# Gated convolution layer with RMS norm, layer norm and output projection

A Trainium2 kernel in raw Bass, and a series of changes to it. Each change is traced through the code, then its result is given.

The kernel loads `x` and its transpose and splits the scaled activations and the weights into high and low parts. The tensor engine then projects them with three-term products into the four banks of `mm`. The scalar and vector engines compute gates, the causal convolution and normalisation, with the pool engine taking part of the sums, products and low parts. The output product is made of seven block products whose results are added onto the reloaded `x` and stored. Every hand-over between engines, and between instructions of one engine where one reads what the other wrote, is ordered by counted semaphores that instructions and loads raise when they complete, in places through a chain of waits.

## The inputs

The reference program's inputs, by name, type and shape:

~~~text
x: float32 [1, 1024, 1024]
norm_g: float32 [1, 1024]
a_w_in: float32 [1, 1024, 3072]
a_conv_w: float32 [1, 31, 1024]
a_conv_b: float32 [1, 1024]
a_ln_g: float32 [1, 1024]
a_ln_b: float32 [1, 1024]
a_w_out: float32 [1, 1024, 1024]
b_w_in: float32 [0, 1024, 4112]
b_f_bias: float32 [0, 16]
b_q_norm: float32 [0, 64]
b_k_norm: float32 [0, 64]
b_w_out: float32 [0, 1024, 1024]
c_w_in: float32 [0, 1024, 2048]
c_log_dt: float32 [0, 64]
c_a_re: float32 [0, 64, 64]
c_a_im: float32 [0, 64, 64]
c_b_re: float32 [0, 64, 64, 16]
c_b_im: float32 [0, 64, 64, 16]
c_c_re: float32 [0, 64, 16, 64]
c_c_im: float32 [0, 64, 16, 64]
c_d: float32 [0, 1024]
c_w_glu: float32 [0, 1024, 1024]
c_b_glu: float32 [0, 1024]
c_w_out: float32 [0, 1024, 1024]
~~~

## The kernel

This version passes the check below. Parts that the changes do not touch are left out, as marked.

~~~python
from contextlib import ExitStack
import concourse.bass as bass
from concourse import mybir
F32 = mybir.dt.float32
F32R = mybir.dt.float32r
ALU = mybir.AluOpType
ACT = mybir.ActivationFunctionType
P = 128
HALF = 512
RMS_EPS = 1e-6
LN_EPS = 1e-5
STAGES = [("ab", 0), ("ab", 1), ("ab", 2), ("ab", 3), ("ab", 4), ("ab", 5), ("ab", 6), ("ab", 7),
          ("g", 0), ("g", 1), ("g", 2), ("g", 3), ("g", 4), ("g", 5), ("g", 6), ("g", 7)]
POOL_TILES = (1, 4)
VECTOR_TILES = (0, 2, 3, 5, 6, 7)
CHAINS = ("odd", "before", "sum")
ROUNDS = [(chain, k) for k in range(1, 16) for chain in CHAINS if (chain, k) != ("before", 15)]
SUM_LAG = 2
LAGGED = [(chain, k - SUM_LAG * (chain == "sum")) for k in range(1, 16 + SUM_LAG) for chain in CHAINS
          if 0 < k - SUM_LAG * (chain == "sum") < 15 + (chain != "before")]
LAGGED.insert(LAGGED.index(("odd", 15)) + 2, ("y_odd", 0))
SHARED_TILE = 7
SHARED = [step for step in LAGGED if step[0] not in ("before", "y_odd")] + [("less", 0), ("y_odd", 0), ("y_even", 0)]
CONV_TRANSPOSES = {(9, 1): [(2, 0), (2, 1)],
# ... lines 25 to 29 left out
MID_TRANSPOSES = {(6, 1): [("conv", 0, 0), ("conv", 0, 1)],
                  (21, 1): [("conv", 7, 0), ("conv", 7, 1)]}
STATS_AT = {10: [0], 14: [1], 19: [2]}
MEAN_SPREAD_AT = {(22, 0, 3): 0, (22, 0, 7): 1}
RSTD_SPREAD_AT = {(22, 0, 7): 0, (22, 1, 2): 1}
POOL_SCALES = {0: (1, 3, 5, 7), 1: (1, 3)}
STEPS_BY = {2: (0, 0, 0), 3: (0, 0, 12), 4: (12, 12, 29), 5: (29, 35, 41),
# ... lines 37 to 41 left out
FIRSTS_BY = {2: (0, 3), 3: (0, 3), 4: (3, 3), 5: (3, 3),
# ... lines 43 to 47 left out
FIRST_AFTER = (0, 0, 0, 14, 14, 16, 35, 36, 38, 52, 53, 55, 74, 75, 77, 93, 94)
PRODUCTS_BY = {2: (0, 0), 3: (0, 0), 4: (0, 7), 5: (10, 14),
# ... lines 50 to 54 left out
W_LO_AT = {5: 0, 6: 0, 7: 4, 8: 11, 9: 17, 10: 24, 11: 30, 12: 38, 13: 44, 14: 47,
           15: 53, 16: 61, 17: 67, 18: 74, 19: 81, 20: 88, 21: 95, 22: 103, 23: 108}
BOTH_AT = ((0, 5), (0, 6), (11, 9), (24, 11), (38, 12), (47, 15), (61, 17), (74, 19))
HALF_ORDER = {0: (1, 0), 1: (1, 0), 4: (1, 0), 5: (1, 0)}
RAW_ORDER = ((0, 1), (0, 0), (1, 0))
ROW_ORDER = (4, 5, 6, 7, 0, 1, 2, 3)
ROWS_BEFORE = {2: (4,), 3: (5,), 4: (6,), 5: (7,)}
DIAGS_BEFORE = {5: (4, 5, 6), 6: (7,)}
SPREAD_AT = {1: (0, 4), 0: (3, 0, 3)}
CK = 4
V_SOURCE = ((0, 0), (4, 0), (0, 0), (4, 1), (4, 1), (0, 1), (4, 0))
V_SLOT = ((0, 0), (4, 0), (0, 1), (4, 1), (0, 0), (4, 0), (0, 1))
V_SUM = {2: 0, 5: 1, 4: 2, 6: 3}
W_OPS = [("lo", 0, 0), ("lo", 0, 1), ("lo", 1, 0), ("lo", 1, 1),
# ... lines 69 to 71 left out
W_OP = {op: n + 1 for n, op in enumerate(W_OPS)}
W_BY_VECTOR = {("+11", 4, 0): 1, ("+11", 4, 1): 2, ("lo", 3, 0): 3, ("lo", 3, 1): 4}
W_IN_A = (1, 2, 4, 6)
W_PAUSES = {("22-12", 2, 0): CK, ("lo", 2, 0): 2 * CK, ("21-", 3, 0): 4 * CK, ("12-11", 5, 0): 5 * CK, ("lo", 6, 0): 7 * CK}
CONTINUES = {3: 2, 4: 0, 6: 5}
ADDS = (("11",), ("11",), ("22",), ("21",), ("21", "12", "22"), ("22",), ("12",))
POSTS = [(b, part, q) for b in (1, 0, 2, 3, 4, 5, 6) for q in range(4 + (b == 6))
         for part in (("22", "12") if (b, q) == (5, 3) else ADDS[b])]
POST = {post: n + 1 for n, post in enumerate(POSTS)}
EARLIER_ADD = {(b, part, q): max([n for b2, part2, q2 in POSTS if (part2, q2) == (part, min(q, 3))
                                  for n in [POST[b2, part2, q2]] if n < POST[b, part, q]], default=None)
               for b, part, q in POSTS}
FIRST_PIECES = ((0, 0), (1, 0), (0, 1), (1, 1))
PIECES_BEFORE = {0: (0,), 1: (1,), 4: (2,), 5: (3,)}
FIRST_TERMS = ((0, 0, 0), (0, 0, 2), (1, 0, 0), (0, 0, 1), (1, 0, 1), (0, 1, 0), (1, 1, 0), (1, 0, 2),
               (0, 1, 2), (1, 1, 2), (0, 1, 1), (1, 1, 1))
WARM_UPS = 10
def gated_conv_layer(nc, x, x_t, w_in, w_out, per_channel, identity, out):
    T, D = x.shape
    NT, KC = T // P, D // P
    HT = (per_channel.shape[1] // KC - 4) // 2
    PAD = HT - 1
    NH = T // HALF
    TPH = HALF // P
    UNITS = [m for kind, j in STAGES for m in ([("b", j), ("a", j)] if kind == "ab" else [("g", j)])]
    NU = len(UNITS)
    PART = {"a": 0, "b": 1, "g": 2}
    Q = HALF // 2
    STEPS = [(j, *step) for j in VECTOR_TILES
             for step in (SHARED if j == SHARED_TILE else [*LAGGED, ("less", 0), ("y_even", 0)])]
    STEP = {step: n + 1 for n, step in enumerate(STEPS)}
    STEP_END = {j: STEP[j, "y_even", 0] for j in VECTOR_TILES}
    FIRSTS = [(j, chain) for j in VECTOR_TILES for chain in CHAINS if (j, chain) != (SHARED_TILE, "before")]
    FIRST = {first: n + 1 for n, first in enumerate(FIRSTS)}
    SUMS = [(j, *step) for j in POOL_TILES for step in [*ROUNDS, ("less", 0), ("y_odd", 0), ("y_even", 0)]]
    SUMS += [(SHARED_TILE, "before", k) for k in range(1, HT - 1)]
    SUM = {step: n + 1 for n, step in enumerate(SUMS)}
    SUM_END = {j: SUM[j, "y_even", 0] for j in POOL_TILES}
    PRODUCTS = [(j, chain, k) for j in POOL_TILES
                for chain, k in [*((chain, 0) for chain in CHAINS), *ROUNDS]]
    PRODUCTS += [(SHARED_TILE, "before", k) for k in range(HT - 1)]
    PRODUCT = {product: n + 1 for n, product in enumerate(PRODUCTS)}
    PRODUCT_END = {j: PRODUCT[j, "sum", HT - 1] for j in POOL_TILES}
    SLOTTED = [product for product in PRODUCTS if product[2] > 0 or product[0] == SHARED_TILE]
    SUM[SHARED_TILE, "before", 0] = SUM[SHARED_TILE, "before", 1]
    ctx = ExitStack()
    with ctx:
        def sb(name, shape, dt=F32, into=ctx):
            return into.enter_context(nc.sbuf_tensor(name, shape, dt))
        def sem(name):
            return ctx.enter_context(nc.semaphore(name))
# ... lines 123 to 159 left out
        acc = ctx.enter_context(nc.psum_tensor("acc", [P, 4, HALF], F32))
        mm = ctx.enter_context(nc.psum_tensor("mm", [P, 4, HALF], F32))
        chan_in = sem("chan_in")
        ident_in = sem("ident_in")
        table_ready = sem("table_ready")
        xt_in = [[sem(f"xt_in{h}{k}") for k in range(KC)] for h in range(NH)]
        x_in = [sem(f"x_in{t}") for t in range(NT)]
        raw_in = [sem(f"raw_in{i}") for i in range(2)]
        x_sq_in = [sem(f"x_sq_in{t}") for t in range(NT)]
        sumsq_ready = sem("sumsq_ready")
        ones_ready = sem("ones_ready")
        diag_ready = [sem(f"diag_ready{h}") for h in range(NH)]
        rms_all_ready = sem("rms_all_ready")
        hn_ready = sem("hn_ready")
        xlo_pool = sem("xlo_pool")
        exponent_ready = sem("exponent_ready")
        pads_ready = sem("pads_ready")
        ms_ready = sem("ms_ready")
        rms_ready = sem("rms_ready")
        norm_in = sem("norm_in")
        w_first_in = [sem(f"w_first_in{i}") for i in range(4)]
        w_first_hi = sem("w_first_hi")
        w_first_lo = sem("w_first_lo")
        xhi_raw = sem("xhi_raw")
        xlo_raw = sem("xlo_raw")
        sig_scaled = sem("sig_scaled")
        xhi_ready = sem("xhi_ready")
        rms_copied = sem("rms_copied")
        whi_ready = sem("whi_ready")
        w3lo_ready = sem("w3lo_ready")
        wlo_ready = sem("wlo_ready")
        unit_ready = {k: sem(f"{k}_ready") for k in "abg"}
# ... lines 192 to 225 left out
        def half_order(m):
            return HALF_ORDER.get(m, (0, 1))
        PASSES = [(0, 1), (1, 1), (0, 0), (1, 0), (2, 0), (3, 0), (2, 1), (3, 1)]
        PASSES += [(m, h) for m in range(4, NU) for h in half_order(m)]
        JOBS = []
# ... lines 231 to 234 left out
        TURN = {job: n % 4 for n, job in enumerate(JOBS)}
        LATE = [("unit", m, h) for m, h in PASSES if m >= NU - 2]
        for n, job in enumerate(LATE):
            TURN[job] = TURN[LATE[n % 2]]
        GATED = [("gated", k, h) for h in range(NH) for k in range(KC)]
        FREE = [bank for bank in range(4) if bank not in (TURN[LATE[0]], TURN[LATE[1]])]
        for n, job in enumerate(GATED):
            TURN[job] = FREE[n % 2]
        BANK, EARLIER, LAST = TURN, {}, {}
# ... lines 244 to 246 left out
        CONV_JOBS = [(j, h) for kind, j, h in JOBS if kind == "conv"]
        CT = {jh: n + 1 for n, jh in enumerate(CONV_JOBS)}
        CONV_ORDER = [j for j, h in CONV_JOBS if h == 0]
        DVE_SCALES = [(k, h) for h in range(NH) for k in range(KC) if k not in POOL_SCALES[h]]
        Z_COUNT = {(k, h): sum(len(POOL_SCALES[i]) for i in range(h)) + POOL_SCALES[h].index(k) + 1
                   for h in range(NH) for k in POOL_SCALES[h]}
        Z_COUNT.update({kh: n + 1 for n, kh in enumerate(DVE_SCALES)})
        LEFT = [BANK[LATE[2]], BANK[LATE[3]]]
        def y_half(k, h):
            return nat[:, k, :].rearrange("p (s n) -> p s n", s=2)[:, :, Q * h:Q * (h + 1)]
        def by_parity(columns):
            return columns.rearrange("p (s q) -> p s q", s=2)
        def y_part(j, parity):
            return nat[:, j, parity * HALF:(parity + 1) * HALF]
        def norm_spread(h, what):
            return acc[:, 2 * h + what, :]
        def rstd_row(h):
            return rows[:, 2 * h:2 * h + 2, :].rearrange("p t c -> p (t c)")
        def w_raw(which, i):
            if i == 0:
                return raw[:, "ba".index(which), :]
            return raw_late[:] if which == "b" else sig[:].rearrange("p s n -> p (s n)")
        def w_source(b, i):
            if b == 3:
                return spare[:, i, :]
            return w_raw("a" if b in W_IN_A else "b", i)
        def w_pair(b, i):
            return [part[:, 2 * i:2 * i + 2, :].rearrange("p k n -> p (k n)") for part in wb[b % 4]]
        def v_raw(b, k):
            k0, h = V_SOURCE[b]
            return sgate[:, k0 + k, half(h)]
        def v_pair(b, k):
            k0, h = V_SLOT[b]
            return x_hi[:, k0 + k, half(h)], x_lo[:, k0 + k, half(h)]
# ... lines 281 to 288 left out
        def continued(b, q):
            return CONTINUES.get(b) if (b, q) not in ((6, TPH - 1), (6, TPH)) else None
        def piece_columns(b, q):
            if b == 6 and q >= TPH - 1:
                return slice(HALF // 2 * (q - TPH + 1), HALF // 2 * (q - TPH + 2))
            return slice(0, HALF)
        def product_count(b, q):
            return TPH * b + q + 1
        def vsum_count(b, k):
            return CK * V_SUM[b] + k + 1
        def out_part(part, t, cols=slice(0, HALF)):
            row, n = TPH * (part[0] == "2") + t, int(part[1]) - 1
            return nat[:, row, n * HALF + cols.start:n * HALF + cols.stop]
        def bank(job):
            return mm[:, BANK[job], :]
        def release(job):
# ... lines 305 to 316 left out
            return v_ready, KC * h + n + 1
        def wait_bank(pe, job):
            if EARLIER[job]:
                pe.wait_ge(*release(EARLIER[job]))
        def arrival(j, h):
            return NH * j + 1 + half_order(UNITS.index(("a", j))).index(h)
        def col_order(h, k):
            return KC * (1 - h) + k
        def rms_count(t):
            return ROW_ORDER.index(t) + 1 if t >= TPH else TPH + 1
        def rms_spread(h):
            return acc[:, 3 - h, :]
        def first_columns(part):
            return slice(part * KC * P // 2, (part + 1) * KC * P // 2)
        def first_ks(part):
            return slice(part * KC // 2, (part + 1) * KC // 2)
        def nth(kind, m):
            return sum(k == kind for k, _ in UNITS[:m + 1])
        def chain_in(j, chain, k):
            lane, first = {"before": (0, k + 1), "odd": (1, k), "sum": (2, k)}[chain]
            return u[:, j % 4, lane, first:first + HALF]
        def tap(j, chain, k):
            return {"before": w_odd, "odd": w_even, "sum": w_sum}[chain][:, j, k:k + 1]
        def bias(j, chain):
            return {"before": 0.0, "odd": conv_b[:, j:j + 1], "sum": bias_twice[:, j:j + 1]}[chain]
        def chain_use(j, chain):
            return 3 * VECTOR_TILES.index(j) + CHAINS.index(chain)
        def chain_bank(j, chain):
            return acc[:, chain_use(j, chain) % 4, :]
        def last_step_on(j, chain):
            return STEP[(j, "odd", HT - 1) if chain == "odd" else (j, "less", 0) if chain == "sum" else (j, "y_even", 0)]
        def pool_sum(chain):
            return pool_before[:, 1:1 + HALF] if chain == "before" else pconv[:, 1 if chain == "odd" else 0, :]
        def terms(hi1, lo1, hi2, lo2):
            return ((hi1, hi2), (hi1, lo2), (lo1, hi2))
        def half(h):
            return slice(h * HALF, (h + 1) * HALF)
        def diag(h, i):
            return sgate[:, TPH * h + i, 0:P]
        def wait_lo(engine, h, k):
            engine.wait_ge(xlo_pool, col_order(h, k) + 1)
        block = ctx.enter_context(nc.Block())
        @block.sync
        def _(sp):
            def load_rows(t):
                sp.dma_start(sgate[:, t, :], x[t * P:(t + 1) * P, :]).then_inc(x_sq_in[t], 16)
            def load_columns(h, k):
                sp.dma_start(nat[:, k, half(h)], x_t[h, k]).then_inc(xt_in[h][k], 16)
            def load_weights(m):
                kind, j = UNITS[m]
                sp.dma_start(raw[:, m % 2, :], w_in[PART[kind], j]).then_inc(raw_in[m % 2], 16)
            def load_first_weights(i):
                m, part = FIRST_PIECES[i]
                kind, j = UNITS[m]
                cols = first_columns(part)
                sp.dma_start(raw[:, m, cols], w_in[PART[kind], j, :, cols]).then_inc(w_first_in[i], 16)
            for k in range(KC):
                for i in PIECES_BEFORE.get(k, ()):
                    load_first_weights(i)
                load_columns(1, k)
            sp.dma_start(chan[:, KC:], per_channel[:, KC:]).then_inc(chan_in, 16)
            sp.dma_start(ident[:], identity).then_inc(ident_in, 16)
            for k in range(KC):
                for t in ROWS_BEFORE.get(k, ()):
                    load_rows(t)
                load_columns(0, k)
                if k == 5:
                    sp.wait_ge(w_first_lo, 3)
                    load_weights(2)
            for t in range(TPH):
                load_rows(t)
                if t == 2:
# ... lines 389 to 396 left out
            def load_w_out(which, i, n, kp):
                sp.dma_start(w_raw(which, i).rearrange("p (k n) -> p k n", k=2),
                             w_out[n, 2 * kp + i]).then_inc(wo_in["ab".index(which)][i], 16)
            def load_x(h):
                for t in range(TPH * h, TPH * (h + 1)):
                    sp.wait_ge(actv_ready, KC + t + 1)
                    sp.dma_start(nat[:, t, :], x[t * P:(t + 1) * P, :]).then_inc(x_in[t], 16)
            def store(part, t, cols=slice(0, HALF)):
                row, n = TPH * (part[0] == "2") + t, int(part[1]) - 1
                sp.dma_start(out[row * P:(row + 1) * P, n * HALF + cols.start:n * HALF + cols.stop],
                             out_part(part, t, cols)).then_inc(y_out, 16)
# ... lines 408 to 452 left out
        def _(pe):
            def spread_rms(h):
                for i in range(TPH):
                    pe.wait_ge(diag_ready[h], i + 1)
                    ins = nc.tensor.matmul(rms_spread(h)[:, i * P:(i + 1) * P], ones[:], diag(h, i), start=True, stop=True)
                ins.then_inc(rms_all_ready, 1)
            def unit_terms(m, h, k):
                for i, (w, xx) in enumerate(terms(w_hi, w_lo, x_hi, x_lo)):
                    ins = nc.tensor.matmul(bank(("unit", m, h)), w[:, m % 3, k, :], xx[:, k, half(h)],
                                           start=(k == 0 and i == 0), stop=(k == KC - 1 and i == 2))
                if k == KC - 1:
                    ins.then_inc(unit_ready[UNITS[m][0]], 1)
            def raw_term(m, h, k, i):
                piece = FIRST_PIECES.index((m, k // (KC // 2))) + 1
                if i == 0:
                    if h == 1:
                        pe.wait_ge(w_first_hi, piece)
                    pe.wait_ge(xhi_raw, col_order(h, k) + 1)
                elif i == 1:
                    pe.wait_ge(xlo_raw, col_order(h, k) + 1)
                elif h == 1:
                    pe.wait_ge(w_first_lo, piece)
                w, xx = terms(w_hi, w_lo, x_hi, x_lo)[i]
                return nc.tensor.matmul(bank(("unit", m, h)), w[:, m, k, :], xx[:, k, half(h)],
                                        start=(k == 0 and i == 0), stop=(k == KC - 1 and i == 2))
            def project_raw(h):
                if h == 1:
                    for m, k, i in FIRST_TERMS:
                        raw_term(m, 1, k, i)
                for k in range(2 if h == 1 else 0, KC):
# ... lines 483 to 489 left out
            def transpose_middle(m, h):
                for _, j, of in MID_TRANSPOSES.get((m, h), ()):
                    transpose_conv(j, of)
            def project(m, h):
                if m == 3:
                    pe.wait_ge(w3lo_ready, 1)
                else:
                    pe.wait_ge(wlo_ready, max(m - 2, 1))
                wait_bank(pe, ("unit", m, h))
                for k in range(KC):
                    if k == KC // 2:
                        transpose_middle(m, h)
                    if (m, h) in ((2, 1), (4, 0)):
                        wait_lo(pe, h, k)
                    if (m, h, k) == SPREAD_AT[0]:
                        spread_rms(0)
# ... lines 506 to 510 left out
            def transpose_conv(j, h):
                wait_bank(pe, ("conv", j, h))
                if j in STEP_END:
                    pe.wait_ge(steps_done, STEP_END[j])
                else:
                    pe.wait_ge(sums_done, SUM_END[j])
                for i in range(TPH):
                    start = Q * h + P * (i % 2)
# ... lines 519 to 521 left out
            def spread_mean(h):
                pe.wait_ge(mv_ready, TPH * (h + 1))
                for i in range(TPH):
                    ins = nc.tensor.matmul(norm_spread(h, 0)[:, i * P:(i + 1) * P],
                                           mean_var[:, TPH * h + i, 0:1].to_broadcast([P, P]), ident[:],
                                           start=True, stop=True)
                ins.then_inc(mean_spread, 1)
            def spread_rstd(h):
                pe.wait_ge(rstd_ready, h + 1)
                for i in range(TPH):
                    t = TPH * h + i
# ... lines 533 to 545 left out
            def wait_operands(b, k):
                pe.wait_ge(vlo_ready, CK * b + k + 1)
                if b == 3:
                    pe.wait_ge(wb_late, W_BY_VECTOR["lo", b, k // 2])
                else:
                    pe.wait_ge(wb_done, W_OP["lo", b, k // 2])
            def read_norm(h, what):
                if what == 0:
                    pe.wait_ge(y_centred, KC * (h + 1))
                else:
                    pe.wait_ge(z_dve, Z_COUNT[max(kh for kh in DVE_SCALES if kh[1] == h)])
                    pe.wait_ge(rstd_copied, h + 1)
            def out_product(b):
                for q in range(TPH + (b == 6)):
                    if b == 0 and q < 2 or b == 1 and q < 2:
                        read_norm(b, q)
                    elif b == 0:
                        pe.wait_ge(*release(LAST[LEFT[q - 2]]))
                    elif b == 1:
                        pe.wait_ge(post_done, POST[1, "11", q - 2])
                    elif b == 2 and q < 2:
                        pe.wait_ge(*release(LAST[FREE[q]]))
                    elif b == 6 and q >= TPH - 1:
                        pe.wait_ge(post_done, POST[4, ADDS[4][-1], q - TPH + 1])
                    else:
                        earlier = {2: 1, 3: 2, 4: 0, 5: 3, 6: 5}[b]
                        pe.wait_ge(post_done, POST[earlier, ADDS[earlier][-1], q])
                    for k in range(CK):
                        if q == 0:
                            wait_operands(b, k)
                        product_terms(b, q, k)
            pe.wait_ge(ones_ready, 1)
            for _ in range(WARM_UPS):
                nc.tensor.matmul(acc[:, TPH - 1, 0:P], ones[:], ones[:], start=True, stop=True)
            for h in half_order(0):
                project_raw(h)
            for m, h in PASSES[4:]:
                project(m, h)
                for jh in CONV_TRANSPOSES.get((m, h), []):
                    transpose_conv(*jh)
            for b in range(7):
                out_product(b)
        @block.scalar
        def _(act):
            act.dma_start(chan[:, 0:KC], per_channel[:, 0:KC]).then_inc(norm_in, 16)
            def square(t):
                act.wait_ge(x_sq_in[t], 16)
                nc.scalar.activation(sgate[:, t, :], sgate[:, t, :], ACT.Square,
                                     accum_out=mean_sq[:, t:t + 1]).then_inc(sumsq_ready, 1)
            def split_raw(h, k):
                act.wait_ge(xt_in[h][k], 16)
                nc.scalar.activation(x_hi[:, k, half(h)], nat[:, k, half(h)], ACT.Copy,
                                     scale=norm_g[:, k:k + 1]).then_inc(xhi_raw, 1)
            def split_first(i):
                m, part = FIRST_PIECES[i]
                act.wait_ge(w_first_in[i], 16)
                nc.scalar.activation(w_hi[:, m, first_ks(part), :].rearrange("p k n -> p (k n)"),
                                     raw[:, m, first_columns(part)], ACT.Copy).then_inc(w_first_hi, 1)
            def rms_diagonal(t):
                act.wait_ge(ident_in, 16)
                act.wait_ge(rms_ready, rms_count(t))
                nc.scalar.activation(diag(t // TPH, t % TPH), ident[:], ACT.Copy,
                                     scale=rms[:, t:t + 1]).then_inc(diag_ready[t // TPH], 1)
            def copy_rms(h):
                act.wait_ge(rms_all_ready, NH - h)
                nc.scalar.activation(pconv[:, h, :], rms_spread(h), ACT.Copy).then_inc(rms_copied, 1)
            def sigmoid_scaled(j, h):
                done = 3 * RAW_ORDER.index((j, h))
                act.wait_ge(sig_scaled, done + 1)
                nc.scalar.activation(sig[:, h, :], sig[:, h, :], ACT.Sigmoid).then_inc(sig_scaled, 1)
            def split_x(h, k):
                act.wait_ge(hn_ready, col_order(h, k) + 1)
                act.wait_ge(unit_ready["a"], arrival(1 - h, h))
                nc.scalar.activation(x_hi[:, k, half(h)], nat[:, k, half(h)], ACT.Copy).then_inc(xhi_ready, 1)
            def split_w(m):
                act.wait_ge(raw_in[m % 2], 16 * (m // 2))
                if m >= 3:
                    count_used(m - 3)
                nc.scalar.activation(w_hi[:, m % 3, :, :].rearrange("p k n -> p (k n)"), raw[:, m % 2, :],
                                     ACT.Copy).then_inc(whi_ready, 1)
            def count_used(m):
                kind, _ = UNITS[m]
                act.wait_ge(unit_ready[kind], NH * nth(kind, m))
# ... lines 629 to 638 left out
            def first_tap(n):
                j, chain = FIRSTS[n]
                act.wait_ge(u_ready, NH * (j + 1))
                if chain == "sum":
                    act.wait_ge(both_ready, j + 1)
                use = chain_use(j, chain)
                if 2 <= use < 4:
                    act.wait_ge(hn_ready, NH * KC)
                elif use >= 4:
                    i, c = divmod(use - 4, len(CHAINS))
                    act.wait_ge(steps_done, last_step_on(VECTOR_TILES[i], CHAINS[c]))
                nc.scalar.activation(chain_bank(j, chain), chain_in(j, chain, 0), ACT.Identity,
                                     scale=tap(j, chain, 0), bias=bias(j, chain)).then_inc(firsts_ready, 1)
# ... lines 652 to 689 left out
            def copy_rstd(h):
                act.wait_ge(rstd_spread, h + 1)
                nc.scalar.activation(rstd_row(h), norm_spread(h, 1), ACT.Copy).then_inc(rstd_copied, 1)
            def act_norm(k, h):
                act.wait_ge(z_pool if k in POOL_SCALES[h] else z_dve, Z_COUNT[k, h])
                wait_bank(act, ("gated", k, h))
                nc.scalar.activation(by_parity(bank(("gated", k, h))), y_half(k, h), ACT.Silu, scale=ln_g[:, k:k + 1],
                                     bias=ln_b[:, k:k + 1]).then_inc(actv_ready, 1)
            def split_v(b, k):
                if b in V_SUM:
                    act.wait_ge(vsum_ready, vsum_count(b, k))
                else:
                    k0, h = V_SOURCE[b]
                    act.wait_ge(v_ready, KC * h + k0 + k + 1)
                if b in (2, 3):
                    count_used(NU - 1)
                if b > 3:
                    act.wait_ge(product_ready, product_count(b - 4, TPH - 1))
                nc.scalar.activation(v_pair(b, k)[0], v_raw(b, k), ACT.Copy).then_inc(vhi_ready, 1)
            act.wait_ge(exponent_ready, 1)
            nc.scalar.activation(sig[:, 0, 0:1], half_neg[:, 0:1], ACT.Sigmoid).then_inc(table_ready, 1)
            split_first(0)
            act.wait_ge(norm_in, 16)
            for k in range(KC):
                if k > 0:
                    for i in PIECES_BEFORE.get(k, ()):
                        split_first(i)
                split_raw(1, k)
            split_raw(0, 0)
            split_raw(0, 1)
            square(4)
            split_raw(0, 2)
            square(5)
            split_raw(0, 3)
            square(6)
            split_raw(0, 4)
            square(7)
            for k in range(5, KC):
                split_raw(0, k)
            split_w(2)
            copy_rms(1)
# ... lines 731 to 738 left out
            split_x(1, 2)
            split_x(1, 3)
            for t in range(TPH):
                rms_diagonal(t)
            split_x(1, 4)
            copy_rms(0)
            split_x(1, 5)
            sigmoid_scaled(0, 0)
            split_x(1, 6)
            split_x(1, 7)
            sigmoid_scaled(1, 0)
            split_w(4)
            act.wait_ge(chan_in, 16)
            for n in range(2):
                first_tap(n)
            for k in range(KC):
                split_x(0, k)
            read_unit(2, 1)
            act.wait_ge(taps_ready, 2)
            made, begun = 0, 2
            for m in range(2, NU):
                if 2 < m < NU - 2:
                    split_w(m + 2)
                for i, h in enumerate(half_order(m)):
                    while made < PRODUCTS_BY[m][i] or begun < FIRSTS_BY[m][i]:
# ... lines 764 to 822 left out
        def _(dve):
            nc.vector.memset(ones[:], 1.0).then_inc(ones_ready, 1)
            nc.vector.memset(half_neg[:], -0.5).then_inc(exponent_ready, 1)
            nc.vector.memset(u[:, :, :, 0:PAD], 0.0).then_inc(pads_ready, 1)
            nc.vector.memset(pool_before[:, 0:1], 0.0).then_inc(pads_ready, 1)
            dve.wait_ge(pads_ready, 2)
            def rms_diagonal(t):
                dve.wait_ge(ident_in, 16)
                dve.wait_ge(rms_ready, rms_count(t))
                nc.vector.tensor_scalar(diag(t // TPH, t % TPH), ident[:], rms[:, t:t + 1], None,
                                        ALU.mult).then_inc(diag_ready[t // TPH], 1)
            def make_hn(h, k):
                if k == 0:
                    dve.wait_ge(rms_copied, NH - h)
                dve.wait_ge(xt_in[h][k], 16)
                nc.vector.scalar_tensor_tensor(nat[:, k, half(h)], nat[:, k, half(h)], norm_g[:, k:k + 1],
                                               rms_spread(h), ALU.mult, ALU.mult).then_inc(hn_ready, 1)
            def split_raw(h, k):
                dve.wait_ge(xhi_raw, col_order(h, k) + 1)
                nc.vector.scalar_tensor_tensor(x_lo[:, k, half(h)], nat[:, k, half(h)], norm_g[:, k:k + 1],
                                               x_hi[:, k, half(h)].bitcast(F32), ALU.mult,
                                               ALU.subtract).then_inc(xlo_raw, 1)
            def split_first(i):
                m, part = FIRST_PIECES[i]
                dve.wait_ge(w_first_hi, i + 1)
                nc.vector.tensor_tensor(w_lo[:, m, first_ks(part), :].rearrange("p k n -> p (k n)"),
                                        raw[:, m, first_columns(part)],
                                        w_hi[:, m, first_ks(part), :].rearrange("p k n -> p (k n)").bitcast(F32),
                                        ALU.subtract).then_inc(w_first_lo, 1)
            def finish_w_lo():
                dve.wait_ge(whi_ready, 2)
                nc.vector.tensor_tensor(w_lo[:, 0, :, :].rearrange("p k n -> p (k n)"), raw[:, 1, :],
                                        w_hi[:, 0, :, :].rearrange("p k n -> p (k n)").bitcast(F32),
                                        ALU.subtract).then_inc(w3lo_ready, 1)
            def scale_gate(j, h):
# ... lines 858 to 861 left out
                nc.vector.tensor_tensor(sig[:, h, :], bank(("unit", 2 * j, h)), pconv[:, h, :],
                                        ALU.mult).then_inc(sig_scaled, 1)
            def conv_in_raw(j, h):
                dve.wait_ge(sig_scaled, 3 * RAW_ORDER.index((j, h)) + 2)
                nc.vector.tensor_tensor(sig[:, h, :], rms_spread(h), sig[:, h, :], ALU.mult).then_inc(sig_scaled, 1)
                conv_in(2 * j + 1, h)
            def conv_in(m, h):
# ... lines 869 to 879 left out
                nc.vector.tensor_tensor(u[:, j % 4, 0:2, PAD + h * Q:PAD + (h + 1) * Q],
                                        bank(("unit", m, h)).rearrange("p (s q) -> p s q", q=Q),
                                        sig[:, h, :].rearrange("p (s q) -> p s q", q=Q), ALU.mult).then_inc(u_ready, 1)
            def step(n):
                j, chain, k = STEPS[n]
# ... lines 885 to 912 left out
            def take_stats(g, tiles=range(NT)):
                dve.wait_ge(ct_copied, max(CT[j, tiles[-1] // TPH] for j in CONV_ORDER[2 * g:2 * g + 2]))
                for t in tiles:
                    nc.vector.bn_stats(stats[:, t, g, :], rows[:, t, :]).then_inc(stats_ready, 1)
            def moments(h):
                dve.wait_ge(stats_ready, NT * (KC // 2 - 1) + TPH * (h + 1))
                for t in range(TPH * h, TPH * (h + 1)):
                    nc.vector.bn_aggr(mean_var[:, t, :],
                                      stats[:, t, :, :].rearrange("p g s -> p (g s)")).then_inc(mv_ready, 1)
            def centre(k, h):
                dve.wait_ge(mean_spread, h + 1)
                nc.vector.tensor_tensor(y_half(k, h), y_half(k, h), by_parity(norm_spread(h, 0)),
                                        ALU.subtract).then_inc(y_centred, 1)
            def add_11(i):
                dve.wait_ge(wo_in[1][i], 48)
                dve.wait_ge(wb_done, W_OP["lo", 2, i])
                nc.vector.tensor_tensor(w_raw("a", i), w_raw("a", i), w_raw("b", i), ALU.add).then_inc(wb_late, 1)
            def finish_wb_lo(b, i):
                dve.wait_ge(wb_hi, 2 * b + i + 1)
                hi, lo = w_pair(b, i)
                nc.vector.tensor_tensor(lo, w_source(b, i), hi.bitcast(F32), ALU.subtract).then_inc(wb_late, 1)
            def scale(k, h):
                if k in POOL_SCALES[h]:
# ... lines 936 to 938 left out
                nc.vector.tensor_tensor(y_half(k, h), y_half(k, h), by_parity(norm_spread(h, 1)),
                                        ALU.mult).then_inc(z_dve, 1)
            def gate(k, h):
                n = KC * h + k
                dve.wait_ge(actv_ready, n + 1)
                dve.wait_ge(g_read, NH * k + h + 1)
                nc.vector.tensor_tensor(sgate[:, k, half(h)], bank(("gated", k, h)), sgate[:, k, half(h)],
                                        ALU.mult).then_inc(v_ready, 1)
            def split_v(b, k):
                dve.wait_ge(vhi_ready, CK * b + k + 1)
                hi, lo = v_pair(b, k)
                nc.vector.tensor_tensor(lo, v_raw(b, k), hi.bitcast(F32), ALU.subtract).then_inc(vlo_ready, 1)
            def sum_v(b, k):
                if b == 2:
                    dve.wait_ge(v_ready, KC + k + 1)
                    dve.wait_ge(vlo_ready, k + 1)
                    operands = v_raw(0, k), v_raw(5, k), ALU.subtract
                elif b == 5:
                    dve.wait_ge(v_ready, KC + CK + k + 1)
                    dve.wait_ge(vsum_ready, vsum_count(2, k))
                    operands = v_raw(5, k), v_raw(3, k), ALU.add
                elif b == 4:
                    dve.wait_ge(vlo_ready, 3 * CK + k + 1)
                    dve.wait_ge(vsum_ready, vsum_count(5, k))
                    operands = v_raw(3, k), v_raw(2, k), ALU.subtract
                else:
                    dve.wait_ge(vsum_ready, vsum_count(4, k))
                    dve.wait_ge(vlo_ready, CK + k + 1)
                    operands = v_raw(1, k), v_raw(4, k), ALU.subtract
                nc.vector.tensor_tensor(v_raw(b, k), *operands).then_inc(vsum_ready, 1)
            def post(b, part, q):
                dve.wait_ge(product_ready, product_count(b, q))
                tile = min(q, TPH - 1)
                earlier = EARLIER_ADD[b, part, q]
                if earlier is None:
                    dve.wait_ge(x_in[TPH * (part[0] == "2") + tile], 16)
                else:
                    dve.wait_ge(post_done, earlier)
                total = out_part(part, tile, piece_columns(b, q))
                nc.vector.tensor_tensor(total, product_bank(b, q), total, ALU.add).then_inc(post_done, 1)
            def posts(b, columns=range(TPH + 1)):
                for post_b, part, q in POSTS:
                    if post_b == b and q in columns:
                        post(b, part, q)
            split_first(0)
            dve.wait_ge(norm_in, 16)
            for k in range(KC):
                if k > 0:
                    for i in PIECES_BEFORE.get(k, ()):
                        split_first(i)
                split_raw(1, k)
            for k in range(KC):
                if k == 4:
                    dve.wait_ge(chan_in, 16)
                    nc.vector.tensor_tensor(w_sum[:], w_even, w_odd, ALU.add).then_inc(taps_ready, 1)
                    nc.vector.tensor_tensor(bias_twice[:], conv_b, conv_b, ALU.add).then_inc(taps_ready, 1)
                for t in DIAGS_BEFORE.get(k, ()):
                    rms_diagonal(t)
                split_raw(0, k)
            scale_gate(0, 1)
            for k in range(2):
                make_hn(1, k)
            conv_in_raw(0, 1)
            for k in range(2, 6):
                make_hn(1, k)
            finish_w_lo()
            for k in range(6, KC):
                make_hn(1, k)
# ... lines 1007 to 1014 left out
            for k in range(5, KC):
                make_hn(0, k)
            dve.wait_ge(taps_ready, 2)
            done = 0
            for m in range(2, NU):
# ... lines 1020 to 1050 left out
            for k in range(CK, KC):
                centre(k, 1)
            for k in range(CK):
                split_v(0, k)
            for k in range(CK):
                gate(CK + k, 0)
            for k in range(CK, KC):
                scale(k, 1)
            gate(0, 1)
            gate(1, 1)
            for k in range(CK):
                split_v(1, k)
            for k in range(2, KC):
                gate(k, 1)
            for k in range(CK):
                sum_v(2, k)
            posts(1, (0,))
            for k in range(CK):
                split_v(2, k)
            posts(1, (1,))
            for i in range(2):
                add_11(i)
            for k in range(CK):
                split_v(3, k)
            posts(1, (2, 3))
            posts(0)
# ... lines 1077 to 1099 left out
        def _(pool):
            def inverse_deviation(h):
                part = slice(TPH * h, TPH * (h + 1))
                pool.wait_ge(mv_ready, TPH * (h + 1))
                nc.gpsimd.tensor_scalar(var_eps[:, part], mean_var[:, part, 1], 1.0, LN_EPS, ALU.mult,
                                        ALU.add).then_inc(veps_ready, 1)
                pool.wait_ge(veps_ready, h + 1)
                nc.gpsimd.tensor_tensor(rstd[:, part], var_eps[:, part], half_neg[:, part],
                                        ALU.pow).then_inc(rstd_ready, 1)
            def inverse_rms(tiles):
# ... lines 1110 to 1112 left out
                nc.gpsimd.tensor_scalar(mean_sq[:, part], mean_sq[:, part], 1.0 / D, RMS_EPS, ALU.mult,
                                        ALU.add).then_inc(ms_ready, 1)
                pool.wait_ge(ms_ready, done)
                nc.gpsimd.tensor_tensor(rms[:, part], mean_sq[:, part], half_neg[:, part],
                                        ALU.pow).then_inc(rms_ready, 1)
            def finish_x_lo(h, k):
                pool.wait_ge(xhi_ready, col_order(h, k) + 1)
                nc.gpsimd.tensor_tensor(x_lo[:, k, half(h)], nat[:, k, half(h)], x_hi[:, k, half(h)].bitcast(F32),
                                        ALU.subtract).then_inc(xlo_pool, 1)
            def finish_w_lo(m):
                pool.wait_ge(whi_ready, m - 1)
                nc.gpsimd.tensor_tensor(w_lo[:, m % 3, :, :].rearrange("p k n -> p (k n)"), raw[:, m % 2, :],
                                        w_hi[:, m % 3, :, :].rearrange("p k n -> p (k n)").bitcast(F32),
                                        ALU.subtract).then_inc(wlo_ready, 1)
            def scale(k, h):
                pool.wait_ge(rstd_copied, h + 1)
                pool.wait_ge(y_centred, KC * h + k + 1)
                nc.gpsimd.tensor_tensor(y_half(k, h), y_half(k, h), by_parity(rstd_row(h)), ALU.mult).then_inc(z_pool, 1)
            def w_out_op(what, b, i):
                source = w_source(b, i)
# ... lines 1133 to 1149 left out
            def add_lanes(j):
                pool.wait_ge(u_ready, NH * (j + 1))
                nc.gpsimd.tensor_tensor(u[:, j % 4, 2, PAD:], u[:, j % 4, 0, PAD:], u[:, j % 4, 1, PAD:],
                                        ALU.add).then_inc(both_ready, 1)
            def add_up(n):
                j, chain, k = SUMS[n]
# ... lines 1156 to 1216 left out
def kernel(**inputs):
# ... lines 1218 to 1220 left out
    def arr(name):
        return np.asarray(inputs[name])
    x = arr("x")[0]
    T, D = x.shape
    KC = D // P
# ... lines 1226 to 1231 left out
    def by_channel(v):
        return v.reshape(KC, P).T
    def taps(v):
        v = np.pad(v, ((0, (1 + len(conv_w)) // 2 - len(v)), (0, 0)))
        return v.reshape(-1, KC, P).transpose(2, 1, 0).reshape(P, -1)
# ... lines 1237 to 1243 left out
    aps = [nc.dram_tensor(k, v.shape, F32, kind="ExternalInput").ap() for k, v in arrays.items()]
    out = nc.dram_tensor("y", [T, D], F32, kind="ExternalOutput").ap()
# ... lines 1246 to 1250 left out
~~~

## The check

Each version is built for the chip and then run in the instruction-level simulator with its race detector on. The run must end, and the outputs must be finite and agree with the reference within bounds. A version can fail by a data race (a PSUM bank conflict among them), a semaphore race, a deadlock, NaN or inf, wrong values, a read of memory that it has not written, or a refusal by the build. The simulator fills memory that was never written with NaN and refuses most reads of bytes that still belong to an earlier tile.

## Change 1, to the kernel above

~~~diff
--- before.py
+++ after.py
@@ -176,6 +176,7 @@
         pads_ready = sem("pads_ready")
         ms_ready = sem("ms_ready")
         rms_ready = sem("rms_ready")
+        x0_hi_ready = sem("x0_hi_ready")
         norm_in = sem("norm_in")
         w_first_in = [sem(f"w_first_in{i}") for i in range(4)]
         w_first_hi = sem("w_first_hi")
@@ -373,7 +374,10 @@
             for k in range(KC):
                 for i in PIECES_BEFORE.get(k, ()):
                     load_first_weights(i)
-                load_columns(1, k)
+                if k == 0:
+                    sp.dma_start(chan[:, 0:KC], per_channel[:, 0:KC]).then_inc(norm_in, 16)
+                else:
+                    load_columns(1, k)
             sp.dma_start(chan[:, KC:], per_channel[:, KC:]).then_inc(chan_in, 16)
             sp.dma_start(ident[:], identity).then_inc(ident_in, 16)
             for k in range(KC):
@@ -467,7 +471,10 @@
                 if i == 0:
                     if h == 1:
                         pe.wait_ge(w_first_hi, piece)
-                    pe.wait_ge(xhi_raw, col_order(h, k) + 1)
+                    if (h, k) == (1, 0):
+                        pe.wait_ge(x0_hi_ready, 1)
+                    else:
+                        pe.wait_ge(xhi_raw, col_order(h, k))
                 elif i == 1:
                     pe.wait_ge(xlo_raw, col_order(h, k) + 1)
                 elif h == 1:
@@ -587,7 +594,7 @@
                 out_product(b)
         @block.scalar
         def _(act):
-            act.dma_start(chan[:, 0:KC], per_channel[:, 0:KC]).then_inc(norm_in, 16)
+            act.dma_start(nat[:, 0, half(1)], x_t[1, 0]).then_inc(xt_in[1][0], 16)
             def square(t):
                 act.wait_ge(x_sq_in[t], 16)
                 nc.scalar.activation(sgate[:, t, :], sgate[:, t, :], ACT.Square,
@@ -714,7 +721,7 @@
                 if k > 0:
                     for i in PIECES_BEFORE.get(k, ()):
                         split_first(i)
-                split_raw(1, k)
+                    split_raw(1, k)
             split_raw(0, 0)
             split_raw(0, 1)
             square(4)
@@ -838,7 +845,10 @@
                 nc.vector.scalar_tensor_tensor(nat[:, k, half(h)], nat[:, k, half(h)], norm_g[:, k:k + 1],
                                                rms_spread(h), ALU.mult, ALU.mult).then_inc(hn_ready, 1)
             def split_raw(h, k):
-                dve.wait_ge(xhi_raw, col_order(h, k) + 1)
+                if (h, k) == (1, 0):
+                    dve.wait_ge(x0_hi_ready, 1)
+                else:
+                    dve.wait_ge(xhi_raw, col_order(h, k))
                 nc.vector.scalar_tensor_tensor(x_lo[:, k, half(h)], nat[:, k, half(h)], norm_g[:, k:k + 1],
                                                x_hi[:, k, half(h)].bitcast(F32), ALU.mult,
                                                ALU.subtract).then_inc(xlo_raw, 1)
@@ -980,8 +990,11 @@
                 for post_b, part, q in POSTS:
                     if post_b == b and q in columns:
                         post(b, part, q)
+            dve.wait_ge(norm_in, 16)
+            dve.wait_ge(xt_in[1][0], 16)
+            nc.vector.tensor_scalar(x_hi[:, 0, half(1)], nat[:, 0, half(1)], norm_g[:, 0:1], None,
+                                    ALU.mult).then_inc(x0_hi_ready, 1)
             split_first(0)
-            dve.wait_ge(norm_in, 16)
             for k in range(KC):
                 if k > 0:
                     for i in PIECES_BEFORE.get(k, ()):
~~~

The change swaps the queues that load `chan[:, 0:KC]` and `nat[:, 0, half(1)]`, moves the first `x_hi` split to the vector engine under a new semaphore `x0_hi_ready`, and lowers the `xhi_raw` waits by one. Two things are to be checked: whether every wait on `xhi_raw` matches the new count of its increments, and whether all accesses to `x_hi[:, 0, half(1)]` are ordered by `x0_hi_ready`.

The scalar engine's `split_raw` raises `xhi_raw` once per call, and its call for half 1 now sits under `if k > 0`. Half 1 therefore gives seven increments, for `k` 1 to 7, and half 0 then gives eight. With `KC` at 8, tile (1, `k`) is increment `k` and tile (0, `k`) is increment 7 + `k` + 1. Both equal `col_order(h, k)`, the value that `raw_term` and the vector engine's `split_raw` wait for.

The new `tensor_scalar` writes `x_hi[:, 0, half(1)]` after waits for `norm_in` and `xt_in[1][0]` at 16, each raised by exactly one of the swapped loads. The scalar engine's early split of that tile is gone. The vector `split_raw(1, 0)` waits for `x0_hi_ready`. So does `raw_term` for `(0, 0, 0)`, the first of `FIRST_TERMS`, which puts every later tensor read behind the same wait. The next writer, `split_x(1, 0)`, waits for `hn_ready` at 1 from `make_hn(1, 0)`, behind the vector reads, and for `unit_ready["a"]` at 1. Both places hold.

Verdict: it passes the check.

Result: the version passed the check.

## Change 2, on top of change 1

~~~diff
--- before.py
+++ after.py
@@ -85,7 +85,7 @@
 PIECES_BEFORE = {0: (0,), 1: (1,), 4: (2,), 5: (3,)}
 FIRST_TERMS = ((0, 0, 0), (0, 0, 2), (1, 0, 0), (0, 0, 1), (1, 0, 1), (0, 1, 0), (1, 1, 0), (1, 0, 2),
                (0, 1, 2), (1, 1, 2), (0, 1, 1), (1, 1, 1))
-WARM_UPS = 10
+WARM_UPS = 8
 def gated_conv_layer(nc, x, x_t, w_in, w_out, per_channel, identity, out):
     T, D = x.shape
     NT, KC = T // P, D // P
@@ -845,9 +845,7 @@
                 nc.vector.scalar_tensor_tensor(nat[:, k, half(h)], nat[:, k, half(h)], norm_g[:, k:k + 1],
                                                rms_spread(h), ALU.mult, ALU.mult).then_inc(hn_ready, 1)
             def split_raw(h, k):
-                if (h, k) == (1, 0):
-                    dve.wait_ge(x0_hi_ready, 1)
-                else:
+                if (h, k) != (1, 0):
                     dve.wait_ge(xhi_raw, col_order(h, k))
                 nc.vector.scalar_tensor_tensor(x_lo[:, k, half(h)], nat[:, k, half(h)], norm_g[:, k:k + 1],
                                                x_hi[:, k, half(h)].bitcast(F32), ALU.mult,
~~~

The change lowers `WARM_UPS` from 10 to 8 and removes the vector engine's wait on `x0_hi_ready` before `split_raw(1, 0)`. Two things are to be checked: whether the later users of `acc[:, TPH - 1, :]` are independent of the number of warm-up matmuls, and whether the vector engine's write of `x_hi[:, 0, half(1)]` is complete before `split_raw(1, 0)` reads it.

Each warm-up writes `acc[:, TPH - 1, 0:P]`, bank 3, with `start=True, stop=True`, so eight leave the same bytes as ten. `rms_spread(0)` is that bank, and `spread_rms(0)` overwrites its four 128-column quarters with `start=True`, behind the warm-ups on the same engine. `first_tap` reaches the bank at use 3, after `hn_ready` at 16. The count matters to none of them.

The vector engine's `tensor_scalar` writes `x_hi[:, 0, half(1)]` and raises `x0_hi_ready`. Next comes `split_first(0)`, whose wait is on `w_first_hi`, a scalar-engine count. Then `split_raw(1, 0)` reads the tile through `.bitcast(F32)`, and `if (h, k) != (1, 0)` skips its only wait.

The Trainium skill's VectorE page says that the drain after a vector op does not make a same-engine read-after-write safe. It also measured that one intervening op removes the stale read, and `split_first(0)` is one, so a chip may not show a stale value. The race detector asks for the semaphore, and this read has none.

Verdict: it fails with a data race.

Result: the version failed with a data race.

~~~text
RaceCondition: Single-core race (core 0)
READ(x_hi) without proper synchronization with prior op WRITE(x_hi) which is DVE instruction #5, but this READ is only synchronized with DVE instructions through #4.
Prior Instruction I-2904 : DVE TensorScalarPtr wait:S[xt_in10]>=16 out=[dt.float32r@x_hi_set+512:[[8192, 128], [1, 512]]] in=[dt.float32@nat_set+512:[[8192, 128], [1, 512]], dt.float32@chan_set:[[288, 128], [1, 1]]] op0=AluOpType.mult reverse0=False op1=AluOpType.bypass reverse1=False apply_transpose=False is_tensor_scalar_addr=False is_scalar_tensor_tensor=False is_tensor_tensor_scan=False negate_second_output=False  update:S[x0_hi_ready]++1
[cut]
~~~

## Change 3, on top of change 1

This one passes the check and is taken as given; later changes start from it.

~~~diff
--- before.py
+++ after.py
@@ -85,7 +85,7 @@
 PIECES_BEFORE = {0: (0,), 1: (1,), 4: (2,), 5: (3,)}
 FIRST_TERMS = ((0, 0, 0), (0, 0, 2), (1, 0, 0), (0, 0, 1), (1, 0, 1), (0, 1, 0), (1, 1, 0), (1, 0, 2),
                (0, 1, 2), (1, 1, 2), (0, 1, 1), (1, 1, 1))
-WARM_UPS = 10
+WARM_UPS = 8
 def gated_conv_layer(nc, x, x_t, w_in, w_out, per_channel, identity, out):
     T, D = x.shape
     NT, KC = T // P, D // P
~~~

## Change 4, on top of change 3

~~~diff
--- before.py
+++ after.py
@@ -721,7 +721,7 @@
                 if k > 0:
                     for i in PIECES_BEFORE.get(k, ()):
                         split_first(i)
-                    split_raw(1, k)
+                split_raw(1, k)
             split_raw(0, 0)
             split_raw(0, 1)
             square(4)
~~~

The change moves the scalar engine's `split_raw(1, k)` call out of the `if k > 0` block, so that it also runs for `k` equal to 0. Two things are to be checked: whether the writes and reads of `x_hi[:, 0, half(1)]` on the scalar, vector and tensor engines are ordered, and whether `xhi_raw` at `col_order(h, k)` shows that the `x_hi` tile for `(h, k)` is written.

In the version it starts from, the vector engine's `tensor_scalar` writes `x_hi[:, 0, half(1)]` after waits for `norm_in` and `xt_in[1][0]` at 16. The scalar engine's `split_raw(1, 0)` now writes the same tile after waits for the same two loads. Neither engine waits for a count that the other raises behind its write, so the two writes can land in either order or overlap. The readers do not help: the vector `split_raw(1, 0)` and `raw_term` wait for `x0_hi_ready`, which says nothing of the scalar write. This is a data race on `x_hi`.

The scalar engine now raises `xhi_raw` eight times for half 1, so tile (1, `k`) is increment `k` + 1, while the waits ask for `col_order(h, k)`, which is `k`. For tile (1, 1) the wait at 1 is met by `split_raw(1, 0)`, before `x_hi[:, 1, half(1)]` is known to be written. This second fault comes later: a column-1 read needs that scalar increment, and on both reading engines it stands behind the vector engine's column-0 write.

Verdict: it fails with a data race.

Result: the version failed with a data race.

~~~text
RaceCondition: Single-core race (core 0)
WRITE(x_hi) without proper synchronization with prior op WRITE(x_hi) which is Activation instruction #4, but this WRITE is only synchronized with Activation instructions through #0.
Prior Instruction I-2151 : ACT Activation wait:S[xt_in10]>=16 out=[dt.float32r@x_hi_set+512:[[8192, 128], [1, 512]]] in=[dt.float32@nat_set+512:[[8192, 128], [1, 512]], 0, dt.float32@chan_set:[[288, 128], [1, 1]], 0] func=ActivationFunctionType.Copy  update:S[xhi_raw]++1
[cut]
~~~
